# A change to a kernel

A Trainium2 kernel in raw Bass. Each change is traced through the code before it is run; then its result is given, and at the end why.

## The inputs

From the reference program:

~~~python
D_MODEL = 1024
BATCH = 1
SEQ = 512
DEPTH = 1
DEC_BATCH = 8
DEC_SEQ = 4
PAST_LEN = 2048
PAGE_SIZE = 128
LRU_WIDTH = D_MODEL // 2
LRU_BLOCKS = 8
LRU_BLOCK_W = LRU_WIDTH // LRU_BLOCKS
CONV_W = 4
RG_C = 8.0
ATTN_WIDTH = D_MODEL - LRU_WIDTH
HEAD_DIM = 64
N_HEADS = ATTN_WIDTH // HEAD_DIM
IDX_HEADS = 8
IDX_DIM = 64
TOPK_MAX = 256
QBLOCK = 128
D_FF = 4 * D_MODEL
ROPE_THETA = 10000.0
EPS = 1e-6
PROJ_SIZES = (LRU_WIDTH, LRU_WIDTH, ATTN_WIDTH, ATTN_WIDTH, ATTN_WIDTH, IDX_HEADS * IDX_DIM, IDX_DIM, IDX_HEADS)
D_IN_PROJ = sum(PROJ_SIZES)
kernel_name = 'hymba_rglru_dsa_step'
_drawn_inputs = setup_inputs
def setup_inputs(seed: int = 0) -> dict:
    key = jax.random.key(seed)
    ks = jax.random.split(key, 24)
    n_pages = PAST_LEN // PAGE_SIZE
    n_pool = (DEC_BATCH * n_pages * 5) // 4
    nrm = lambda k, shape, s: jax.random.normal(k, shape, jnp.float32) * s
    page_table = jax.random.permutation(ks[0], n_pool)[:DEC_BATCH * n_pages].reshape(DEC_BATCH, n_pages).astype(jnp.int32)
    u = jax.random.uniform(ks[1], (DEPTH, LRU_WIDTH), jnp.float32, 0.9, 0.999)
    a0 = u ** (1.0 / RG_C)
    lam = jnp.log(a0 / (1.0 - a0))
    return {
        'x_prompt': nrm(ks[2], (BATCH, SEQ, D_MODEL), 1.0),
        'x_sample': nrm(ks[3], (DEC_BATCH, DEC_SEQ, D_MODEL), 1.0),
        'cache_k': nrm(ks[4], (DEPTH, n_pool, PAGE_SIZE, N_HEADS, HEAD_DIM), 1.0),
        'cache_v': nrm(ks[5], (DEPTH, n_pool, PAGE_SIZE, N_HEADS, HEAD_DIM), 1.0),
        'cache_kidx': nrm(ks[6], (DEPTH, n_pool, PAGE_SIZE, IDX_DIM), 1.0),
        'state_h': nrm(ks[7], (DEPTH, DEC_BATCH, LRU_WIDTH), 0.5),
        'state_conv': nrm(ks[8], (DEPTH, DEC_BATCH, CONV_W - 1, LRU_WIDTH), 1.0),
        'page_table': page_table,
        'g_pre_mix': 1.0 + nrm(ks[9], (DEPTH, D_MODEL), 0.02),
        'w_in': nrm(ks[10], (DEPTH, D_MODEL, D_IN_PROJ), D_MODEL ** -0.5),
        'conv_w': nrm(ks[11], (DEPTH, CONV_W, LRU_WIDTH), CONV_W ** -0.5),
        'conv_b': nrm(ks[12], (DEPTH, LRU_WIDTH), 0.01),
        'w_a': nrm(ks[13], (DEPTH, LRU_BLOCKS, LRU_BLOCK_W, LRU_BLOCK_W), LRU_BLOCK_W ** -0.5),
        'b_a': nrm(ks[14], (DEPTH, LRU_WIDTH), 0.01),
        'w_i': nrm(ks[15], (DEPTH, LRU_BLOCKS, LRU_BLOCK_W, LRU_BLOCK_W), LRU_BLOCK_W ** -0.5),
        'b_i': nrm(ks[16], (DEPTH, LRU_WIDTH), 0.01),
        'lam': lam,
        'w_out': nrm(ks[17], (DEPTH, D_MODEL, D_MODEL), D_MODEL ** -0.5),
        'g_post_mix': 1.0 + nrm(ks[18], (DEPTH, D_MODEL), 0.02),
        'g_pre_ffn': 1.0 + nrm(ks[19], (DEPTH, D_MODEL), 0.02),
        'w_ff1': nrm(ks[20], (DEPTH, D_MODEL, D_FF), D_MODEL ** -0.5),
        'w_ff2': nrm(ks[21], (DEPTH, D_FF, D_MODEL), D_FF ** -0.5),
        'g_post_ffn': 1.0 + nrm(ks[22], (DEPTH, D_MODEL), 0.02),
    }
def setup_inputs(seed=0):
    import zlib
    import numpy as np
    out = dict(_drawn_inputs(seed))
    spreads = {}
    factors = {'b_a': 22.439, 'b_i': 8.0, 'g_post_mix': 10.704, 'g_pre_ffn': 39.181, 'g_post_ffn': 58.803}
    for name, (base, spread) in spreads.items():
        noise = np.random.default_rng([zlib.crc32(name.encode()), seed]).standard_normal(out[name].shape)
        drawn = base * np.exp(spread * noise) if base else spread * noise
        out[name] = __import__('jax').numpy.asarray(drawn.astype(out[name].dtype))
    for name, factor in factors.items():
        out[name] = (out[name] * factor).astype(out[name].dtype)
    return out
~~~

## The kernel

This version passes the check below. Parts that the changes do not touch are left out, as marked.

~~~python
from contextlib import ExitStack
import concourse.bass as bass
from concourse import mybir
P = 128
F32 = mybir.dt.float32
F32R = mybir.dt.float32r
I32 = mybir.dt.int32
ALU = mybir.AluOpType
ACT = mybir.ActivationFunctionType
AX_X = mybir.AxisListType.X
D_MODEL = 1024
SEQ = 512
# ... lines 13 to 15 left out
NT = SEQ + NS
HALF = NT // 2
# ... lines 18 to 25 left out
KT = D_MODEL // P
# ... lines 27 to 43 left out
SCALE = HD ** -0.5
IDX_SCALE = (HD ** -0.5) * (NH ** -0.5)
G_PRE_MIX, G_POST_MIX, G_PRE_FFN, G_POST_FFN = 0, 8, 16, 24
CONV_W0, CONV_B, B_A, B_I, LAM, H0, CONV0 = 32, 48, 52, 56, 60, 64, 96
NPAR = 192
E_QI, E_KW, E_Q, E_K, E_V, E_XL, E_GATE, E_WO, E_MIX = 0, 8, 10, 18, 26, 31, 39, 47, 63
PIECE = KT * P
AHEAD = 3
# ... lines 52 to 57 stand in the diff
SECOND = ("M6", "M5", "M7", "M4", "M3")
def done(name, j):
    if name in ("M1", "M2"):
        return 2 * j + (1 if name == "M1" else 2)
    return 2 * HT + 5 * j + SECOND.index(name) + 1
def added(name, j):
# ... lines 64 to 78 stand in the diff
SLOTS = 4
V_ORDER = (4, 0, 1, 2, 3)
MID_VALUES = 19
NH_ORDER = (4, 5, 6, 7, 0, 1, 2, 3)
OUT_ORDER = ((0, 1, 2, 3, 4, 5, 6, 7), (0, 4, 5, 6, 7, 1, 2, 3))
CHUNKS = 4
CHUNK = PAST // CHUNKS
ROW = CHUNK + NS
def build(nc, xT_d, par_d, w_in_d, w_value_d, w_kw_d, w_out_d, w_mlp_d, wgate_d, ck_d, cv_d, ci_d, steps_d, pages_d,
          ident_d, rope_d, causal_d, ind_d, newmask_d, keyoff_d, yT_d, kT_d, v_d, kiT_d, lru_d):
    with ExitStack() as ctx:
# ... lines 90 to 93 left out
        bank = [ctx.enter_context(nc.psum_tensor(f"bank{i}", [P, 512], F32)) for i in range(8)]
# ... lines 95 to 104 left out
        wring = region("wring", [P, 2, 4096])
        arena = region("arena", [P, 17872])
        scp = region("scp", [P, 1152])
# ... lines 108 to 111 left out
        h_rest = over("h_rest", [P, 2 * FT, HALF], "arena", 0)
        value3 = over("value3", [P, 2 * KT, HALF], "regM", 0)
        value4 = over("value4", [P, KT, HALF], "lx", NT)
        raw_at = (("scp", 0), ("wring", 4096), ("wring", 4096 + PIECE), ("wring", 0))
        hi_at = (("qbd", 0), ("wring", 4096 + 2 * PIECE), ("wring", 4096 + 3 * PIECE), ("wring", PIECE))
        w_raw = [over(f"w_raw{s}", [P, PIECE], *raw_at[s], dt=F32) for s in range(4)]
        w_lo = [over(f"w_lo{s}", [P, PIECE], *raw_at[s]) for s in range(4)]
        w_hi = [over(f"w_hi{s}", [P, PIECE], *hi_at[s]) for s in range(4)]
# ... lines 120 to 122 left out
        x_hi = [over(f"x_hi{m}", [P, KT, P], "wring", 4096 + m * PIECE) for m in range(CT)]
        x_lo = [over(f"x_lo{m}", [P, KT, P], "wring", m * PIECE) for m in range(CT)]
        mix_lo = over("mix_lo", [P, KT, NT], "regM", 0)
        mix_low = over("mix_low", [P, CT, NT], "arena", 12960)
        mix_high = [over("mix_high0", [P, CT, HALF], "lx", NT), over("mix_high1", [P, CT, HALF], "arena", 3 * 2048)]
        wo_at = [("qbd", 0)] + [("arena", m * PIECE) for m in range(6)] + [("arena", 17864 - PIECE)]
        wo_hi = [over(f"wo_hi{m}", [P, KT, P], *wo_at[m]) for m in range(KT)]
        def mix_hi(k, hf):
            return mix_low[:, k, hf * HALF:(hf + 1) * HALF] if k < CT else mix_high[hf][:, k - CT, :]
# ... lines 132 to 137 left out
        wgate = region("wgate", [P, 2, CT, P])
        ident = sb("ident", [P, P])
        averager = sb("averager", [P, P])
        causal = sb("causal", [P, P])
        ind = sb("ind", [P, GRP, P])
        ind_r = sb("ind_r", [P, GRP, P], F32R)
        wT = sb("wT", [NS, GRP, P])
        wm = sb("wm", [P, GRP, NS])
        newmask = sb("newmask", [P, NS])
        par = sb("par", [P, NPAR])
        keyoff = sb("keyoff", [P, 1])
# ... lines 149 to 155 stand in the diff
        s3_at = [("wring", 2 * PIECE + BLOCK), ("kw_diag", 0), ("wring", 5 * PIECE + BLOCK)]
        places = {"S2": a11_at, "S4": a12_at, "S3": s3_at, "A22": a22_at, "S1": s1_at}
        b_raw = {b: [over(f"{b}_raw{i}", [P, BLOCK], *at, dt=F32) for i, at in enumerate(ats)] for b, ats in places.items()}
        b_lo = {b: [over(f"{b}_lo{i}", [P, BLOCK], *at) for i, at in enumerate(ats)] for b, ats in places.items()}
        hi_places = {"S2": [("qbd", 0), ("wring", 6 * PIECE + BLOCK)], "S1": [("qbd", BLOCK), ("wring", 0)],
                     "S3": [("wring", 4 * PIECE), ("wring", BLOCK)], "S4": [("wring", 4 * PIECE + BLOCK), ("wring", PIECE)],
# ... lines 162 to 167 stand in the diff
        top = sb("top", [P, TOPK_S])
        least = sb("least", [P, 1])
        counts = sb("counts", [P, 2])
        counts4 = sb("counts4", [NS, CHUNKS, 2])
        room4 = sb("room4", [NS, CHUNKS])
        room = sb("room", [P, 1])
        pack = sb("pack", [P, CT, 36])
        sp = sb("sp", [P, 8 * CT])
# ... lines 176 to 197 left out
        at = 0
        def carve(n):
            nonlocal at
            at += n
            return arena[:, at - n:at]
# ... lines 203 to 212 left out
        work_p = arena[:, at:at + 1152]
# ... lines 214 to 228 left out
        xcs = [lx[:, i * NT:(i + 1) * NT] for i in range(2)]
        gi, ga, dd, aa = (lx[:, i * NT:(i + 1) * NT] for i in range(2, 6))
        rstd = lx[:, 0:NT]
        relu_t = lx[:, 5 * NT:6 * NT].rearrange("p (s t) -> p s t", s=2)
        def by_tiles(place, n):
            return place.rearrange("p (k t) -> p k t", t=HALF)[:, 0:n, :]
        h_all = by_tiles(arena[:, 0:2 * FT * HALF], 2 * FT)
        h11, h22, h12, h21 = (h_all[:, i * HT:(i + 1) * HT, :] for i in range(4))
# ... lines 237 to 242 stand in the diff
        def h_hi(k):
            part, c = (hn_hi, hn_lo)[k // KT % 2], half_cols[k // HT]
            return part[:, k % KT, c]
        half_cols = [slice(hf * HALF, (hf + 1) * HALF) for hf in range(2)]
        def roots_before(name):
            return sum(b is not None for n, banks in NORMS[:NORM[name]] for b in banks)
        w_tile = [[wring[:, s, m * PIECE:(m + 1) * PIECE].rearrange("p (k c) -> p k c", k=KT) for m in range(CT)] for s in range(2)]
        w_value = wring[:, 1, :].rearrange("p (k c) -> p k c", k=KT)
# ... lines 251 to 349 left out
        piece_in = [sem(f"piece_in{s}") for s in range(4)]
# ... lines 351 to 354 left out
        w_hi_rd = sem("w_hi_rd")
        w_lo_rd = sem("w_lo_rd")
        piece_mm = sem("piece_mm")
        mlp_ev = sem("mlp_ev")
        prod_mm = sem("prod_mm")
# ... lines 360 to 363 left out
        t_rd = sem("t_rd")
        w_sum_rd = sem("w_sum_rd")
        a11_in = [sem(f"a11_in{i}") for i in range(2)]
        late_in = [sem(f"late_in{i}") for i in range(2)]
        s1_base = [sem(f"s1_base{i}") for i in range(2)]
        s3_base = [sem(f"s3_base{i}") for i in range(2)]
# ... lines 370 to 375 left out
        act_step = sem("act_step")
        pool_step = sem("pool_step")
        def a_block(name, j):
            return w_mlp_d[j + (HT if name in ("A21", "A22") else 0)][:, slice(0, BLOCK) if name in ("A11", "A21") else slice(BLOCK, PIECE)]
        def value_hi(name, k):
            return {"T1": hn_hi[:, k, half_cols[1]], "T2": hn_hi[:, KH + k, half_cols[1]], "T3": value3[:, k, :],
                    "B22": value3[:, KT + k, :], "T4": value4[:, k, :]}[name]
        def value_lo(name, k):
# ... lines 384 to 391 stand in the diff
            slot = TILE_SLOT[block]
            src = w_out_d[(block - OUT0) * CT:(block - OUT0 + 1) * CT] if block >= OUT0 else w_in_d[block * CT:(block + 1) * CT]
            for m in tiles:
                eng.dma_start(wring[:, slot, m * PIECE:(m + 1) * PIECE], src[m]).then_inc(w_in[slot][m], 16)
        @block.sync
        def _(eng):
            for i in range(4):
                c = slice(i * 2 * NT, (i + 1) * 2 * NT)
# ... lines 400 to 410 left out
            eng.dma_start(wgate[:, :, :, :], wgate_d).then_inc(const_in, 16)
            load_tiles(eng, Q, range(CT))
            page_regs = [eng.alloc_register(f"page{b4}") for b4 in range(4)]
            def stream(s, slot, landed, table, freed, uses):
                eng.load(page_regs, steps[0:1, bass.ds(s * 4, 4)])
# ... lines 416 to 418 left out
                for b4 in range(4):
                    eng.dma_start(slot[:, b4, :], table[bass.ds(page[b4], 1), :, :].rearrange("a p c -> p (a c)")).then_inc(landed, 16)
# ... lines 421 to 424 left out
            def index_keys(j):
                eng.load(page_regs, steps[0:1, j * 4:(j + 1) * 4])
# ... lines 427 to 442 left out
            values(0, 0, k_mm, KSTEPS - 3)
            values(1, 1, k_mm, KSTEPS - 1)
            values(2, 2, k_mm, KSTEPS)
            values(3, 3, st_tr, 5)
            with eng.Fori(0, KSTEPS // SLOTS - 1) as i:
                for j in range(SLOTS):
                    values(i * SLOTS + (SLOTS + j), j, v_mm, i * SLOTS + (j + 1))
# ... lines 450 to 456 stand in the diff
            eng.wait_ge(gemm_mm, E_WO + 13)
            piece(1, 1)
            piece(2, 2)
            eng.wait_ge(gemm_mm, E_WO + 16)
            piece(3, 3)
            for n in range(4, HT):
# ... lines 463 to 469 stand in the diff
                    load("S3", 1)
            eng.wait_ge(prod_mm, done("M2", 12))
# ... lines 472 to 486 stand in the diff
                    load("S1", j + 3)
                    eng.wait_ge(prod_mm, done("M7", j))
                    load("S3", j + 3)
# ... lines 490 to 496 stand in the diff
            eng.wait_ge(prod_mm, done("M3", HT - 1))
            piece(3, FT + 3)
            for i in range(4, 2 * FT):
                eng.wait_ge(piece_mm, i - 3)
                piece(i % 4, FT + i % FT)
            for k in range(KT):
                eng.wait_ge(y_rd, KT + k + 1)
# ... lines 504 to 509 left out
        @block.gpsimd
        def _(eng):
# ... lines 512 to 516 left out
            def gather(dst, rows, index, landed):
                eng.indirect_dma_start(dst, None, rows, bass.IndirectOffsetOnAxis(ap=index, axis=0)).then_inc(landed, 16)
# ... lines 519 to 523 left out
            def index_keys(first, last):
                for n in range(first, last):
# ... lines 526 to 557 left out
            for m in range(CT):
                eng.dma_start(wring[:, 0, m * PIECE:(m + 1) * PIECE], w_out_d[m]).then_inc(out_in[m], 16)
# ... lines 560 to 569 left out
            def sum1(n):
                eng.wait_ge(s1_base[n % 2], 16 * (n // 2 + 1))
                eng.dma_start(b_raw["S1"][place("S1", n)][:, :], a_block("A21", n), accum_op=ALU.add).then_inc(s1_in[n % 2], 16)
            def sum3(n):
                eng.wait_ge(neg_rd, n + 1)
                eng.dma_start(b_raw["S3"][place("S3", n)][:, :], a_block("A21", n), accum_op=ALU.add).then_inc(s3_in[n % 2], 16)
# ... lines 576 to 581 left out
        @block.scalar
        def _(eng):
# ... lines 584 to 597 left out
            def root_mean_square(norm):
# ... lines 599 to 601 left out
                for b, c in zip(NORMS[NORM[norm]][1], half_cols):
                    if b is not None:
                        nc.scalar.activation(out[:, c], bank[b][:, 0:HALF], ACT.Sqrt, bias=eps[:, 0:1]).then_inc(rms_rd, 1)
            root_mean_square("in")
            def rotary_tile(t, e, parts=P, scores=None):
                if t >= 2:
                    eng.wait_ge(rope_out, t - 1)
                for hf in range(2):
# ... lines 610 to 612 left out
                    c = slice(hf * HALF, (hf + 1) * HALF)
                    nc.scalar.copy(raw[0:parts, t % 2, c], src[0:parts, 0:HALF])
                    for q in range(parts // 32):
                        last = nc.scalar.copy(swp[32 * q:32 * q + 32, t % 2, c], src[32 * (q ^ 1):32 * (q ^ 1) + 32, 0:HALF])
                    if parts == HD:
                        last = nc.scalar.copy(kw[HD:HD + NH, c], src[HD:HD + NH, 0:HALF])
# ... lines 619 to 663 left out
            eng.dma_start(wring[:, 1, :], w_value_d).then_inc(w_value_in, 16)
# ... lines 665 to 675 left out
            def round_weights(block, m):
                eng.wait_ge(w_in[0][m], 16 * TILE_SLOT[:block + 1].count(0))
                if block == XL and m < 3:
                    eng.wait_ge(v_piece, m + 1)
                elif block == XL:
                    eng.wait_ge(gemm_mm, E_XL)
                nc.scalar.copy(x_hi[m][:, :, :], w_tile[0][m]).then_inc(x_hi_rd, 1)
            def lru_gates(c, u):
# ... lines 684 to 688 left out
                nc.scalar.activation((ga, gi)[gate][:, hf * HALF:(hf + 1) * HALF], bank[6 + u % 2][:, 0:HALF],
# ... lines 690 to 740 left out
            def recurrent_half(m, hf):
                src = gemm_out(E_XL + 2 * m + hf)
                if hf == 0:
                    nc.scalar.copy(xl[:, m, 3:3 + HALF], src[:, 0:HALF]).then_inc(gemm_ev, 1)
                else:
                    n = SEQ - HALF
                    nc.scalar.copy(xl[:, m, 3 + HALF:3 + SEQ], src[:, 0:n])
# ... lines 748 to 750 left out
            def gate_out(m, hf):
                src = gemm_out(E_GATE + 2 * m + hf)
                nc.scalar.copy(mixT[:, m, hf * HALF:(hf + 1) * HALF], src[:, 0:HALF]).then_inc(gemm_ev, 1)
            def gate_gelus():
# ... lines 755 to 757 left out
                for hf in range(2):
                    src = gemm_out(E_GATE + 6 + hf)
                    nc.scalar.activation(mixT[:, 3, half_cols[hf]], src[:, 0:HALF], ACT.Gelu_apprx_tanh).then_inc(gemm_ev, 1)
# ... lines 761 to 866 left out
            def mixer_out(hf, i):
# ... lines 868 to 870 left out
                nc.scalar.activation(oT[:, m, c], src[:, 0:HALF], ACT.Identity, scale=par[:, G_POST_MIX + m:G_POST_MIX + m + 1])
                nc.scalar.activation(sqT[:, m, c], src[:, 0:HALF], ACT.Square).then_inc(gemm_ev, 1)
# ... lines 873 to 875 left out
                    nc.scalar.activation(sqT[:, k, half_cols[hf]], xT[:, k, half_cols[hf]], ACT.Square).then_inc(sq_rd, 1)
            def round_input(hf, tiles_):
                for k in tiles_:
                    eng.wait_ge(hn_f, hf * KT + k + 1)
                    nc.scalar.copy(hn_hi[:, k, half_cols[hf]], hn_f32[hf][:, k, :]).then_inc(hn_hi_rd, 1)
            def round_piece(n):
                eng.wait_ge(piece_in[n % 4], 16 * (n // 4 + 1))
                if n >= 4:
# ... lines 884 to 890 stand in the diff
            for m in range(KT):
                mixer_out(0, m)
                if m == 0:
                    round_output_weights(3)
                    sample_heads_out()
                    round_output_weights(4)
                if m == 1:
                    nc.scalar.activation(root_eps[:, :], eps[:, :], ACT.Sqrt)
# ... lines 899 to 924 left out
            def keep_m1(j):
                eng.wait_ge(prod_mm, done("M1", j))
                nc.scalar.copy(m1[:, j, :], bank[2 * (j % 3)][:, 0:HALF]).then_inc(m1_rd, 1)
            def hidden(r, name, j):
                h = {"C11": h11, "C21": h21, "C22": h22, "C12": h12}[name][:, j, :]
# ... lines 930 to 933 left out
            def late_hidden(name, j):
                hidden(HT + 3 * j + ("C21", "C22", "C12").index(name), name, j)
            def negate(n):
                eng.wait_ge(s3_base[n % 2], 16 * (n // 2 + 1))
                a = b_raw["S3"][place("S3", n)][:, :]
                nc.scalar.activation(a, a, ACT.Identity, scale=-1.0).then_inc(neg_rd, 1)
            def round_values(name, first, last):
                for k in range(first, last):
                    if name == "B22":
                        eng.wait_ge(hn_f, 2 * KT)
                    else:
                        eng.wait_ge(t_rd, 4 * k + ("T1", "T2", "T3", "T4").index(name) + 1)
                    nc.scalar.copy(value_hi(name, k), value_f32(name, k)).then_inc(hn_hi_rd, 1)
# ... lines 947 to 952 stand in the diff
                    eng.wait_ge(prod_mm, done({"S2": "M6", "S3": "M7", "S1": "M5", "A22": "M4", "S4": "M3"}[name], n - 2))
                elif n == 1:
                    eng.wait_ge(prod_mm, done("M2", 13 if name == "S2" else 15))
                else:
                    eng.wait_ge(prod_mm, done("M2", 12 if name in ("S2", "S1") else 13))
                nc.scalar.copy(b_hi[name][n % 2][:, :], b_raw[name][place(name, n)][:, :]).then_inc(w_hi_rd, 1)
            def round_hidden(half, k):
                nc.scalar.copy(h_hi(k), h_all[:, hidden_tile_at(half, k), :]).then_inc(h_hi_rd, 1)
            def output(half, m):
                c = half_cols[half]
                eng.wait_ge(piece_mm, half * FT + 4 * m + 4)
                src = bank[m % 4]
                nc.scalar.activation(sqO[:, m, :], src[:, 0:HALF], ACT.Square)
                nc.scalar.activation(fT[:, m, c], src[:, 0:HALF], ACT.Identity, scale=par[:, G_POST_FFN + m:G_POST_FFN + m + 1]).then_inc(mlp_ev, 1)
            eng.wait_ge(state_stored, 16 * 4)
            for j in range(HT):
                if j in (3, 4):
                    residual_squares(1, range(3 * j - 9, 3 * j - 6))
# ... lines 971 to 977 stand in the diff
                if j == 7:
                    root_mean_square("x1")
                if j == 8:
                    negate(0)
                if 10 <= j < 14:
                    round_values("T2", j - 10, j - 9)
                    round_values("T1", j - 10, j - 9)
                if j == 12:
                    negate(1)
                if j == 14:
                    round_block("S2", 0)
                    round_block("S1", 0)
                    round_values("T3", 0, 2)
                if j == 15:
                    round_block("S3", 0)
                    round_values("T3", 2, KH)
                    round_block("S4", 0)
                if j >= 2:
                    hidden(j - 2, "C11", j - 2)
            round_values("T4", 0, KH)
            hidden(HT - 2, "C11", HT - 2)
            round_values("B22", 0, KH)
            hidden(HT - 1, "C11", HT - 1)
# ... lines 1001 to 1024 stand in the diff
            eng.wait_ge(prod_mm, done("M5", HT - 1))
            eng.wait_ge(h_rd, HT + 3 * (HT - 1) + 1)
            for k in range(HT, HT + KT):
                round_hidden(0, k)
            late_hidden("C22", HT - 1)
            round_last_piece(2)
            for k in range(HT + KT, FT):
# ... lines 1032 to 1034 left out
            for half in range(2):
                for i in range(FT):
# ... lines 1037 to 1041 left out
                    if n + AHEAD < 2 * FT:
                        round_last_piece(n + AHEAD)
# ... lines 1044 to 1049 left out
        @block.vector
        def _(eng):
# ... lines 1052 to 1119 left out
            for u in range(24):
                n, h = u // NH + 1, u % NH
                nk = P * (n + 1)
                acc = scp[:, SCP_AT[n]:SCP_AT[n] + nk]
# ... lines 1124 to 1131 left out
            for n in range(1, QB):
                last = scp[:, SCP_AT[n] + n * P:SCP_AT[n] + (n + 1) * P]
                link(vec.tensor_tensor(last, last, causal[:, :], ALU.add))
            link(vec.tensor_copy(work_p, scp[:, :]))
# ... lines 1136 to 1143 left out
            link(vec.tensor_tensor(work_p, work_p, scp[:, :], ALU.not_equal))
            vec.tensor_scalar(scp[:, :], work_p, -OUT_OF_REACH, OUT_OF_REACH, ALU.mult, ALU.add).then_inc(pmask_rd, 1)
# ... lines 1146 to 1158 left out
            def quarter(c):
                return slice(NS * c, NS * c + NS)
# ... lines 1161 to 1190 left out
            for c in range(1, CHUNKS):
                link(vec.tensor_tensor(room4[:, c:c + 1], room4[:, c - 1:c], counts4[:, c - 1, 1:2], ALU.subtract))
# ... lines 1193 to 1198 left out
            def rest_of_weights(n):
                m = n % CT
                eng.wait_ge(x_hi_rd, n + 1)
                vec.tensor_tensor(x_lo[m][:, :, :], w_tile[0][m], x_hi[m][:, :, :].bitcast(F32), ALU.subtract).then_inc(x_lo_rd, 1)
# ... lines 1203 to 1246 left out
            def sample_masked(n):
                g, c = n // 5, n % 5
                cols = slice(c * 512, min((c + 1) * 512, NKEY))
# ... lines 1250 to 1266 left out
            for n in range(KT):
                eng.wait_ge(nh_hi_rd, n + 1)
                k = NH_ORDER[n]
                vec.tensor_tensor(nh_lo[:, k, :], hnT[:, k, :], nh_hi(k).bitcast(F32), ALU.subtract).then_inc(nh_lo_rd, 1)
# ... lines 1271 to 1303 left out
            def masked(u):
                n, h = u // NH, u % NH
                nk = P * (n + 1)
                mask = causal[:, :] if n == 0 else scp[:, SCP_AT[n]:SCP_AT[n] + nk]
# ... lines 1308 to 1321 left out
            def rest_of_recurrent(c):
                eng.wait_ge(mix_hi_rd, c + 1)
                vec.tensor_tensor(mix_lo[:, c, :], mixT[:, c, :], mix_low[:, c, :].bitcast(F32), ALU.subtract).then_inc(mix_lo_rd, 1)
            def rest_of_heads(hf, m):
                c = half_cols[hf]
                eng.wait_ge(mix_hi_rd, CT + hf * CT + m + 1)
                vec.tensor_tensor(mix_lo[:, CT + m, c], mixT[:, CT + m, c], mix_high[hf][:, m, :].bitcast(F32), ALU.subtract).then_inc(mix_lo_rd, 1)
            def rest_of_output_weights(m):
                eng.wait_ge(wo_hi_rd, m + 1)
                vec.tensor_tensor(wo_lo(m)[:, :, :], w_tile[m // CT][m % CT], wo_hi[m][:, :, :].bitcast(F32), ALU.subtract).then_inc(wo_lo_rd, 1)
# ... lines 1332 to 1342 left out
                if u == 25:
                    rest_of_output_weights(0)
                if 32 <= u < 36:
                    rest_of_heads(0, u - 32)
            sample_out(1)
            for m in range(1, KT):
                rest_of_output_weights(m)
                if m >= CT:
# ... lines 1351 to 1357 stand in the diff
                eng.wait_ge(hn_hi_rd, hf * KT + k + 1)
                vec.tensor_tensor(hn_lo[:, k, c], hn_f32[hf][:, k, :], hn_hi[:, k, c].bitcast(F32), ALU.subtract).then_inc(hn_lo_rd, 1)
            def values(k):
# ... lines 1361 to 1372 stand in the diff
                    vec.tensor_tensor(value_lo(name, k), value_f32(name, k), value_hi(name, k).bitcast(F32), ALU.subtract).then_inc(hn_lo_rd, 1)
            def weights(name, n):
                return b_raw[name][place(name, n)][:, :]
            def s2(n):
                eng.wait_ge(a11_in[n % 2], 16 * (n // 2 + 1))
# ... lines 1378 to 1384 stand in the diff
                eng.wait_ge(w_hi_rd, split_block(name, n))
                vec.tensor_tensor(b_lo[name][place(name, n)][:, :], weights(name, n), b_hi[name][n % 2][:, :].bitcast(F32),
                                  ALU.subtract).then_inc(w_lo_rd, 1)
            def add(name, j):
                bank_of, dst, src = {"C11": ("M2", h11, m1), "U1": ("M6", h12, m1), "U2": ("M7", h22, h12), "T": ("M5", h12, h12),
                                     "C21": ("M4", h21, h22), "C22": ("M5", h22, h22), "C12": ("M3", h12, h12)}[name]
                eng.wait_ge(prod_mm, done(bank_of, j))
                if name == "C11":
# ... lines 1393 to 1397 left out
                vec.tensor_tensor(dst[:, j, :], b[:, 0:HALF], src[:, j, :], ALU.add).then_inc(c_rd, 1)
            def sum_of_squares(hf, landed, counts, first=1, last=KT, order=OUT_ORDER[0]):
                c, total = half_cols[hf], order[0]
                for k in range(first, last):
                    eng.wait_ge(landed, counts + k + 1)
# ... lines 1403 to 1449 left out
            def normalized_input(hf, k):
# ... lines 1451 to 1454 left out
                vec.scalar_tensor_tensor(out=hn_f32[hf][:, k, :], in0=xT[:, k, c], scalar=par[:, G_PRE_FFN + k:G_PRE_FFN + k + 1],
                                         in1=rstd[:, c], op0=ALU.mult, op1=ALU.mult).then_inc(hn_f, 1)
            def rest_of_hidden(half, k):
                at = hidden_tile_at(half, k)
                eng.wait_ge(h_hi_rd, half * FT + k + 1)
                vec.tensor_tensor(h_rest[:, at, :], h_all[:, at, :], h_hi(k).bitcast(F32), ALU.subtract).then_inc(h_lo_rd, 1)
            def rest_of_last_piece(i):
                eng.wait_ge(w_hi_rd, SPLIT + i + 1)
                vec.tensor_tensor(w_lo[i % 4][:, :], w_raw[i % 4][:, :], w_hi[i % 4][:, :].bitcast(F32), ALU.subtract).then_inc(w_lo_rd, 1)
# ... lines 1464 to 1480 left out
            sum_of_squares(1, gemm_ev, E_WO + KT, first=6, order=OUT_ORDER[1])
            rest_of_piece(2)
            for j in range(HT):
# ... lines 1484 to 1492 left out
                if j == 3:
                    for k in range(6, KT):
                        residual(1, k)
                    sum_of_squares(1, sq_rd, KT, first=1, last=4)
                if j == 4:
                    sum_of_squares(1, sq_rd, KT, first=4, last=KT)
                if j == 6:
                    s2(0)
                    s4(0)
                if j == 7:
                    inverse_rms("x1")
                if 7 <= j < 11:
# ... lines 1505 to 1511 stand in the diff
                    rest_of_values("T1", j - 9, j - 8)
                if j == 13:
                    rest_of_block("S2", 0)
                    rest_of_block("S1", 0)
                    rest_of_values("T3", 0, 2)
                if j == 14:
                    rest_of_block("S3", 0)
                    rest_of_values("T3", 2, KH)
                    rest_of_block("S4", 0)
                if j == 15:
                    rest_of_values("T4")
            add("C11", HT - 1)
            for j in range(HT):
# ... lines 1525 to 1529 left out
                    s2(n)
                if j >= 1:
                    add("C12", j - 1)
                else:
                    rest_of_values("B22")
                if n < HT:
                    s4(n)
                rest_of_block("A22", j)
# ... lines 1538 to 1551 stand in the diff
            add("C22", HT - 1)
            for k in range(HT, HT + KT):
                rest_of_hidden(0, k)
            add("C12", HT - 1)
            rest_of_last_piece(2)
            for k in range(HT + KT, FT):
                rest_of_hidden(0, k)
            for half in range(2):
                for i in range(FT):
# ... lines 1561 to 1568 left out
                    if n + AHEAD < 2 * FT:
                        rest_of_last_piece(n + AHEAD)
# ... lines 1571 to 1576 left out
        @block.tensor
        def _(eng):
            pe = nc.tensor
            def mean_square(norm, squares, k, first=0):
                for b, c in zip(NORMS[NORM[norm]][1], half_cols):
                    if b is not None:
                        ins = pe.matmul(bank[b][:, 0:HALF], averager[:, :], squares[:, k, c], start=(k == first), stop=(k == KT - 1))
# ... lines 1584 to 1588 left out
            def product(e, hf, lhs, rhs, parts=P, ready=None, middle=None):
                slot_free(e)
                for k in range(KT):
                    if ready:
                        ready(k)
                    ins = pe.matmul(bank[e % 4][0:parts, 0:HALF], lhs(k), rhs[:, k, hf * HALF:(hf + 1) * HALF],
# ... lines 1595 to 1601 left out
            def weights(block, m):
                slot = TILE_SLOT[block]
                if block == OUT0:
                    eng.wait_ge(out_in[m], 16)
                    return w_tile[slot][m]
                eng.wait_ge(w_in[slot][m], 16 * TILE_SLOT[:block + 1].count(slot))
                return w_tile[slot][m]
            eng.wait_ge(averager_rd, 1)
            def squares_in(first, last):
                for i in range(first, last):
                    eng.wait_ge(sq_pair, i + 1)
                    mean_square("in", hnT, 2 * i + 1, first=1)
# ... lines 1614 to 1641 left out
            for u in range(0, 24, 2):
# ... lines 1643 to 1646 left out
                elif u == 2:
                    eng.wait_ge(wm_rd, 1)
                for hh in range(2):
                    half = slice(HD * hh, HD * hh + HD)
# ... lines 1651 to 1681 left out
            def key_scores(s):
# ... lines 1683 to 1686 left out
                elif s == 0:
# ... lines 1688 to 1694 left out
            def lru_gate(c, u):
# ... lines 1696 to 1703 left out
                pe.matmul(bank[6 + n % 2][:, 0:HALF], wgate[:, u // 2, c, :], xcs[c % 2][:, hf * HALF:(hf + 1) * HALF],
                          start=True, stop=True).then_inc(lg_mm, 1)
            def half_product(block, e, hf, m, middle=None):
                w = weights(block, m)
# ... lines 1708 to 1716 left out
            def value_tile(i):
                j, e = V_ORDER[i], E_V + i
                slot_free(e)
                for k in range(KT):
# ... lines 1721 to 1726 left out
                    if j < 4 and k % 2 == 1:
                        if k == KT - 1:
                            ins.then_inc(gemm_mm, 1)
                        elif i == 4:
# ... lines 1731 to 1747 left out
            def sample_mask(n):
                g, c = n // 5, n % 5
                cols = slice(c * 512, min((c + 1) * 512, NKEY))
# ... lines 1751 to 1753 left out
                elif n >= 2:
                    eng.wait_ge(sm_ev, n - 1)
                rows = slice(NS * min(c, 3), NS * min(c, 3) + NS)
                taken = smask[rows, 0:CHUNK] if c < 4 else smask[rows, CHUNK:ROW]
                pe.matmul(bank[4 + n % 2][:, 0:cols.stop - cols.start], ind_r[rows, g, :], taken, start=True, stop=True).then_inc(sm_mm, 1)
            def sample_transposes(n):
# ... lines 1760 to 1764 left out
                elif n == 5:
                    eng.wait_ge(sm_ev, 10)
                elif n > 5:
                    eng.wait_ge(st_ev, n)
                elif n >= 2:
# ... lines 1770 to 1794 left out
            def split_product(e, hf, m, p, passes, first, last):
# ... lines 1796 to 1798 left out
                for n in range(KT):
                    k = NH_ORDER[n]
                    for name in passes:
# ... lines 1802 to 1804 left out
                        ins = pe.matmul(bank[e % 4][:, 0:HALF], lhs, rhs, start=(first and n == 0 and name == passes[0]),
                                        stop=(last and n == KT - 1 and name == passes[-1]))
                    yield ins
            def split_half(block, first_e, m, hf, middle=None):
                p, e = (block - XL) * CT + m, first_e + 2 * m + hf
# ... lines 1810 to 1877 left out
            def att_scores(w_):
# ... lines 1879 to 1883 left out
                for hh in range(2):
                    half = slice(HD * hh, HD * hh + HD)
                    pe.matmul(bank[2 + hh][:, 0:P * (n + 1)], qT[half, m, n * P:(n + 1) * P], kT[half, m, 0:P * (n + 1)],
                              start=True, stop=True).then_inc(pa_s, 1)
            def att_transposes(u):
# ... lines 1889 to 1892 left out
                elif u == 0:
# ... lines 1894 to 1909 left out
            for u in range(ATT_UNITS + 5):
# ... lines 1911 to 1918 left out
                elif u % 3 == 1 and MID_VALUES + 1 + u // 3 < KSTEPS:
# ... lines 1920 to 1930 left out
            def mean_of_output(norm, sums):
                eng.wait_ge(sum_rd, sums)
                for b in NORMS[NORM[norm]][1]:
                    if b is not None:
                        pe.matmul(bank[b][:, 0:HALF], averager[:, :], sqO[:, 0, :], start=True, stop=True).then_inc(ssq_mm, 1)
            def mean_of_sum(norm, sums, total=0):
                eng.wait_ge(sum_rd, sums)
                for b, c in zip(NORMS[NORM[norm]][1], half_cols):
                    if b is not None:
                        ins = pe.matmul(bank[b][:, 0:HALF], averager[:, :], sqT[:, total, c], start=True, stop=True)
                ins.then_inc(ssq_mm, 1)
            def mixer_product(e, hf, m, opening):
# ... lines 1943 to 1945 left out
                for k in range(KT):
                    if opening and (hf, k) == (0, 0):
                        eng.wait_ge(mix_lo_rd, CT)
                    elif opening and k >= CT:
# ... lines 1950 to 1952 left out
                    for n, (lhs, rhs) in enumerate(passes):
                        ins = pe.matmul(bank[e % 4][:, 0:HALF], lhs, rhs, start=(k == 0 and n == 0), stop=(k == KT - 1 and n == 2))
# ... lines 1955 to 1964 left out
            def three_passes(out, s, rhs_hi, rhs_lo, first, last, ready=None):
                passes = ((w_hi, rhs_hi), (w_hi, rhs_lo), (w_lo, rhs_hi))
                for k in range(KT):
                    if ready:
                        ready(k)
                    for i, (lhs, rhs) in enumerate(passes):
                        ins = pe.matmul(out, lhs[s][:, k * P:(k + 1) * P], rhs(k), start=(first and k == 0 and i == 0),
                                        stop=(last and k == KT - 1 and i == 2))
                return ins
            def product(b, lhs_hi, lhs_lo, rhs_hi, rhs_lo, ready=None):
                for k in range(KH):
                    at = slice(k * P, (k + 1) * P)
                    if ready:
                        ready(k)
                    for i, (lhs, rhs) in enumerate(((lhs_hi, rhs_hi), (lhs_hi, rhs_lo), (lhs_lo, rhs_hi))):
                        ins = pe.matmul(bank[b][:, 0:HALF], lhs[:, at], rhs(k), start=(k == 0 and i == 0), stop=(k == KH - 1 and i == 2))
                ins.then_inc(prod_mm, 1)
            def first_product(second, j):
                s, c = j % 4, half_cols[0]
                cols = slice(BLOCK * second, BLOCK * second + BLOCK)
                if second:
# ... lines 1986 to 1994 stand in the diff
                block, value = {"M6": ("S2", "T2"), "M5": ("S1", "T1"), "M7": ("S3", "T3"), "M4": ("A22", "T4"), "M3": ("S4", "B22")}[name]
                eng.wait_ge(w_lo_rd, split_block(block, j))
                if j == 0:
                    eng.wait_ge(hn_lo_rd, split_value(value))
                q = 5 * j + SECOND.index(name) - 8
                if q >= 0:
                    eng.wait_ge(c_rd, added(("U1", "C22", "U2", "C21", "C12")[q % 5], q // 5))
                else:
                    eng.wait_ge(m1_rd, HT)
                    eng.wait_ge(c_rd, added("C11", HT - (1 if q > -6 else 2)))
                product(late_bank(name, j), b_hi[block][j % 2][:, :], b_lo[block][place(block, j)][:, :], lambda k: value_hi(value, k),
                        lambda k: value_lo(value, k))
            def output_tile(half, m, s):
                for p in range(4):
                    eng.wait_ge(w_lo_rd, m * 4 + (SPLIT + half * FT + p + 1))
# ... lines 2010 to 2012 left out
                    three_passes(bank[s][:, 0:HALF], p, lambda k: h_hi(p * KT + k), lambda k: h_rest[:, hidden_tile_at(half, p * KT + k), :],
# ... lines 2014 to 2022 left out
            for j in range(HT):
                late_product("M6", j)
                late_product("M5", j)
# ... lines 2026 to 2039 left out
def kernel(x_prompt, x_sample, cache_k, cache_v, cache_kidx, state_h, state_conv, page_table, g_pre_mix, w_in, conv_w,
# ... lines 2041 to 2063 left out
    w2 = a["w2"][0].reshape(4, KT, P, KT, P).transpose(3, 0, 2, 1, 4).reshape(FT, P, PIECE)
    w_mlp = np.concatenate([w1, w2], axis=0)
    w_kw = wi[:, 3072:3144].reshape(KT, P, 72).transpose(1, 0, 2)
    wgate = np.zeros((P, 2, CT, P), f4)
    for n, w in enumerate((a["w_a"][0], a["w_i"][0])):
        for j in range(8):
            o = HD * (j % 2)
            wgate[o:o + HD, n, j // 2, o:o + HD] = w[j]
# ... lines 2072 to 2088 left out
    arrays = {
        "xT": xT, "par": par, "w_in": w_in_tiles, "w_value": blocks(part["v"], 512)[0], "w_kw": w_kw, "w_out": blocks(a["w_out"][0], P),
        "w_mlp": w_mlp, "wgate": wgate,
# ... lines 2092 to 2113 left out
~~~

## The check

Each version is built for the chip and then run in the instruction-level simulator with its race detector on. The run must end, and the outputs must be finite and agree with the reference within bounds. A version can fail by a data race, a semaphore race, a deadlock, NaN or inf, wrong values, a read of memory that it has not written, or a refusal by the build. The simulator fills memory that was never written with NaN and refuses most reads of bytes that still belong to an earlier tile.

## Change 1, to the kernel above

~~~diff
--- before.py
+++ after.py
@@ -52,6 +52,7 @@
 HT = FT // 2
 KH = KT // 2
 BLOCK = PIECE // 2
+WHOLE = range(3, 10)
 LATE = ("S2", "S1", "S3", "S4", "A22")
 SUMS = ("S2", "S4")
 VALUES = ("T2", "T1", "T3", "T4", "B22")
@@ -64,15 +65,17 @@
     return j + 1 if name == "C11" else HT + 6 * j + ("U1", "U2", "T", "C21", "C22", "C12").index(name) + 1
 def late_bank(name, j):
     return (6 + 5 * j + SECOND.index(name)) % 8
+def split_tiles(j):
+    return sum(i not in WHOLE for i in range(j + 1))
 def split_block(name, n):
-    return HT + 5 * n + LATE.index(name) + 1
+    return split_tiles(HT - 1) + 5 * n + LATE.index(name) + 1
 def summed(name, n):
     return 2 * n + SUMS.index(name) + 1
 def split_value(name, k=KH - 1):
     at = VALUES.index(name)
     return KT + (2 * k + at + 1 if at < 2 else KH * at + k + 1)
 HIDDEN = 4 * HT
-SPLIT = 6 * HT
+SPLIT = 5 * HT + split_tiles(HT - 1)
 SCP_AT = {1: 0, 2: 256, 3: 640}
 KSTEPS = GRP * NPG
 ATT_UNITS = QB * NH
@@ -149,7 +152,7 @@
         pages = sb("pages", [P, 4, NPG // 2], I32)
         row_i = sb("row_i", [P, 4, NPG // 2], I32)
         kw_diag = region("kw_diag", [P, KT * 72])
-        a11_at = [("wring", 3 * PIECE), ("scp", 0)]
+        a11_at = [("wring", 3 * PIECE), ("scp", 0), ("wgate", BLOCK)]
         a12_at = [("wgate", 0), ("scp", BLOCK), ("wring", 7 * PIECE)]
         a22_at = [("wring", 3 * PIECE + BLOCK), ("wring", 7 * PIECE + BLOCK)]
         s1_at = [("wring", 2 * PIECE), ("wgate", BLOCK), ("wring", 5 * PIECE)]
@@ -162,6 +165,8 @@
                      "A22": [("wring", 6 * PIECE), ("wring", PIECE + BLOCK)]}
         b_hi = {b: [over(f"{b}_hi{i}", [P, BLOCK], *at) for i, at in enumerate(ats)] for b, ats in hi_places.items()}
         def place(name, n):
+            if name == "S2":
+                return 2 if n == HT - 1 else n % 2
             return n % len(places[name])
         wkw = kw_diag[:, :].rearrange("p (k c) -> p k c", k=KT)
         m8 = sb("m8", [P, 3, 8])
@@ -237,6 +242,8 @@
         m1 = h21
         hn_f32 = [by_tiles(arena[:, 12960 - KT * HALF:12960], KT), h22[:, 0:KT, :]]
         t2 = h22[:, KT:KT + KH, :]
+        t1 = h22[:, KT + KH:HT, :]
+        t4 = h12[:, 0:KH, :]
         sqO = by_tiles(lx[:, NT:NT + KT * HALF], KT)
         def hidden_tile_at(half, k):
             return (k if half == 0 else 2 * HT + k) if k < HT else (3 * HT if half == 0 else HT) + k - HT
@@ -384,8 +391,8 @@
             return {"T1": hn_lo[:, k, half_cols[1]], "T2": hn_lo[:, KH + k, half_cols[1]], "T3": value3[:, KH + k, :],
                     "B22": value3[:, KT + KH + k, :], "T4": value4[:, KH + k, :]}[name]
         def value_f32(name, k):
-            first, second = hn_f32
-            return {"T1": first[:, k, :], "T2": t2[:, k, :], "T3": second[:, k, :], "B22": second[:, KH + k, :], "T4": first[:, KH + k, :]}[name]
+            second = hn_f32[1]
+            return {"T1": t1[:, k, :], "T2": t2[:, k, :], "T3": second[:, k, :], "B22": second[:, KH + k, :], "T4": t4[:, k, :]}[name]
         block = ctx.enter_context(nc.Block())
         N_CONST = 8
         def load_tiles(eng, block, tiles):
@@ -450,7 +457,7 @@
             def piece(s, n):
                 eng.dma_start(w_raw[s][:, :], w_mlp_d[n]).then_inc(piece_in[s], 16)
             def load(name, n):
-                block, landed = {"S2": ("A11", a11_in), "S4": ("A12", late_in), "A22": ("A22", late_in), "S1": ("A22", s1_base), "S3": ("A11", s3_base)}[name]
+                block, landed = {"S2": ("A11", a11_in), "S4": ("A12", late_in), "A22": ("A22", piece_in[2:]), "S1": ("A22", s1_base), "S3": ("A11", s3_base)}[name]
                 eng.dma_start(b_raw[name][place(name, n)][:, :], a_block(block, n)).then_inc(landed[n % 2], 16)
             eng.wait_ge(pa_m, ATT_UNITS)
             piece(0, 0)
@@ -463,7 +470,7 @@
                 eng.wait_ge(prod_mm, done("M2", n - 4))
                 piece(n % 4, n)
                 if n == 4:
-                    for name in ("S1", "S3", "S2", "S4", "A22"):
+                    for name in ("S1", "S3", "S2", "S4"):
                         load(name, 0)
                 if n == 6:
                     load("S1", 1)
@@ -472,15 +479,19 @@
             load("S2", 1)
             load("S4", 1)
             eng.wait_ge(prod_mm, done("M2", 14))
-            load("A22", 1)
+            load("A22", 0)
             eng.wait_ge(w_sum_rd, summed("S2", 0))
             load("S1", 2)
             load("S3", 2)
-            for j in range(HT):
+            for j in range(HT - 2):
                 eng.wait_ge(prod_mm, done("M6", j))
+                if j == 0:
+                    load("A22", 1)
                 if j + 2 < HT:
+                    load("S4", j + 2)
+                    if j + 2 == HT - 1:
+                        eng.wait_ge(prod_mm, done("M5", j))
                     load("S2", j + 2)
-                    load("S4", j + 2)
                 if j + 3 < HT:
                     eng.wait_ge(w_sum_rd, summed("S2", j + 1))
                     eng.wait_ge(prod_mm, done("M5", j))
@@ -490,7 +501,9 @@
                 if j + 2 < HT:
                     eng.wait_ge(prod_mm, done("M4", j))
                     load("A22", j + 2)
+            eng.wait_ge(prod_mm, done("M5", HT - 2))
             piece(0, FT)
+            eng.wait_ge(prod_mm, done("M6", HT - 1))
             piece(1, FT + 1)
             eng.wait_ge(prod_mm, done("M4", HT - 1))
             piece(2, FT + 2)
@@ -884,7 +897,7 @@
                     eng.wait_ge(prod_mm, done("M2", n - 4))
                 nc.scalar.copy(w_hi[n % 4][:, :], w_raw[n % 4][:, :]).then_inc(w_hi_rd, 1)
             def round_last_piece(i):
-                eng.wait_ge(piece_in[i % 4], 16 * (4 + i // 4 + 1))
+                eng.wait_ge(piece_in[i % 4], 16 * ((HT // 4 if i % 4 < 2 else HT // 4 + HT // 2) + i // 4 + 1))
                 if i >= 4:
                     eng.wait_ge(piece_mm, i - 3)
                 nc.scalar.copy(w_hi[i % 4][:, :], w_raw[i % 4][:, :]).then_inc(w_hi_rd, 1)
@@ -947,6 +960,8 @@
             def round_block(name, n):
                 if name == "S3":
                     eng.wait_ge(s3_in[n % 2], 16 * (n // 2 + 1))
+                elif name == "A22":
+                    eng.wait_ge(piece_in[2 + n % 2], 16 * (HT // 4 + n // 2 + 1))
                 else:
                     eng.wait_ge(w_sum_rd, summed("S2" if name in ("S1", "S2") else "S4", n))
                 if n >= 2:
@@ -971,7 +986,7 @@
                 if j == 5:
                     residual_squares(1, range(6, KT))
                 keep_m1(j)
-                if j + AHEAD < HT:
+                if j + AHEAD < HT and j + AHEAD not in WHOLE:
                     round_piece(j + AHEAD)
                 if j == 0:
                     root_mean_square("mix1")
@@ -1001,24 +1016,25 @@
             for j in range(HT):
                 n = j + 1
                 round_block("A22", j)
+                if n == HT:
+                    round_last_piece(0)
                 if j >= 1:
                     late_hidden("C21", j - 1)
                 if n < HT:
                     round_block("S2", n)
+                    round_block("S1", n)
                 if j + 2 < HT:
                     negate(j + 2)
                 if j >= 1:
                     late_hidden("C22", j - 1)
                 if n < HT:
-                    round_block("S1", n)
+                    round_block("S3", n)
+                else:
+                    round_last_piece(1)
                 if j >= 1:
                     late_hidden("C12", j - 1)
                 if n < HT:
-                    round_block("S3", n)
                     round_block("S4", n)
-                else:
-                    round_last_piece(0)
-                    round_last_piece(1)
                 eng.wait_ge(h_rd, j + 1)
                 round_hidden(0, j)
             late_hidden("C21", HT - 1)
@@ -1351,7 +1367,7 @@
                     rest_of_heads(1, m - CT)
             eng.wait_ge(x_again, 16)
             def rest_of_piece(n):
-                eng.wait_ge(w_hi_rd, n + 1)
+                eng.wait_ge(w_hi_rd, split_tiles(n))
                 vec.tensor_tensor(w_lo[n % 4][:, :], w_raw[n % 4][:, :], w_hi[n % 4][:, :].bitcast(F32), ALU.subtract).then_inc(w_lo_rd, 1)
             def rest_of_input(hf, k):
                 c = half_cols[hf]
@@ -1361,12 +1377,12 @@
                 b11, b21 = (hn_f32[0][:, i + k, :] for i in (0, KH))
                 b12, b22 = (hn_f32[1][:, i + k, :] for i in (0, KH))
                 eng.wait_ge(hn_f, KT + 2 * k + 2)
-                vec.tensor_tensor(b11, b12, b11, ALU.subtract).then_inc(t_rd, 1)
+                vec.tensor_tensor(t1[:, k, :], b12, b11, ALU.subtract).then_inc(t_rd, 1)
                 eng.wait_ge(t_rd, 4 * k + 1)
-                vec.tensor_tensor(t2[:, k, :], b22, b11, ALU.subtract).then_inc(t_rd, 1)
+                vec.tensor_tensor(t2[:, k, :], b22, t1[:, k, :], ALU.subtract).then_inc(t_rd, 1)
                 vec.tensor_tensor(b12, b12, b22, ALU.subtract).then_inc(t_rd, 1)
                 eng.wait_ge(t_rd, 4 * k + 2)
-                vec.tensor_tensor(b21, b21, t2[:, k, :], ALU.subtract).then_inc(t_rd, 1)
+                vec.tensor_tensor(t4[:, k, :], b21, t2[:, k, :], ALU.subtract).then_inc(t_rd, 1)
             def rest_of_values(name, first=0, last=KH):
                 for k in range(first, last):
                     eng.wait_ge(hn_hi_rd, split_value(name, k))
@@ -1378,7 +1394,7 @@
                 eng.wait_ge(s1_in[n % 2], 16 * (n // 2 + 1))
                 vec.tensor_tensor(weights("S2", n), weights("S1", n), weights("S2", n), ALU.subtract).then_inc(w_sum_rd, 1)
             def s4(n):
-                eng.wait_ge(late_in[n % 2], 32 * (n // 2 + 1))
+                eng.wait_ge(late_in[n % 2], 16 * (n // 2 + 1))
                 eng.wait_ge(w_sum_rd, summed("S2", n))
                 vec.tensor_tensor(weights("S4", n), weights("S4", n), weights("S2", n), ALU.subtract).then_inc(w_sum_rd, 1)
             def rest_of_block(name, n):
@@ -1505,7 +1521,7 @@
                     normalized_input(1, j - 7)
                     normalized_input(1, KH + j - 7)
                     values(j - 7)
-                if j + AHEAD < HT:
+                if j + AHEAD < HT and j + AHEAD not in WHOLE:
                     rest_of_piece(j + AHEAD)
                 if 9 <= j < 13:
                     rest_of_values("T2", j - 9, j - 8)
@@ -1538,14 +1554,15 @@
                 if n < HT:
                     rest_of_block("S2", n)
                     rest_of_block("S1", n)
-                    rest_of_block("S3", n)
+                else:
+                    rest_of_last_piece(0)
                 add("U1", j)
                 if n < HT:
+                    rest_of_block("S3", n)
                     rest_of_block("S4", n)
                 add("U2", j)
                 add("T", j)
                 if n == HT:
-                    rest_of_last_piece(0)
                     rest_of_last_piece(1)
                 rest_of_hidden(0, j)
             add("C21", HT - 1)
@@ -1986,9 +2003,19 @@
                     if j >= 3:
                         eng.wait_ge(c_rd, added("C11", j - 3))
                 else:
-                    eng.wait_ge(w_lo_rd, j + 1)
+                    if j in WHOLE:
+                        eng.wait_ge(piece_in[s], 16 * (j // 4 + 1))
+                    else:
+                        eng.wait_ge(w_lo_rd, split_tiles(j))
                     if j >= 3:
                         eng.wait_ge(m1_rd, j - 2)
+                if j in WHOLE:
+                    for k in range(KH):
+                        at = slice(BLOCK * second + k * P, BLOCK * second + (k + 1) * P)
+                        ins = pe.matmul(bank[2 * (j % 3) + second][:, 0:HALF], w_raw[s][:, at], hn_f32[0][:, KH * second + k, :],
+                                        start=(k == 0), stop=(k == KH - 1))
+                    ins.then_inc(prod_mm, 1)
+                    return
                 product(2 * (j % 3) + second, w_hi[s][:, cols], w_lo[s][:, cols], lambda k: hn_hi[:, KH * second + k, c],
                         lambda k: hn_lo[:, KH * second + k, c], (lambda k: eng.wait_ge(hn_lo_rd, KH * second + k + 1)) if j == 0 else None)
             def late_product(name, j):
~~~

### Trace

1. The hunks in order:
- `WHOLE`=3..9, `split_tiles`, and new `split_block` and `SPLIT`.
- A third S2 home at wgate+512, with a `place` rule that uses it only for n=15.
- Views `t1` (h22[12:16]) and `t4` (h12[0:4]); `value_f32` follows them.
- A22 loads signal `piece_in[2:]` instead of `late_in`.
- Sync loads are reordered; its loop shrinks to `range(HT - 2)`; the waits before `piece(0, FT)` and `piece(1, FT+1)` change.
- `round_last_piece` and A22 rounding get new counts. `round_piece` and `rest_of_piece` skip WHOLE.
- Scalar and Vector late loops are reordered. `values` writes `t1` and `t4`; `s4` waits 16, not 32.
- PE multiplies WHOLE pieces directly as `w_raw` × `hn_f32[0]`.

2. Sizes: D_FF=4096 gives FT=32, HT=16. KT=8, KH=4, PIECE=1024, BLOCK=512, HALF=272. Do the split counts agree? Pieces 0,1,2 give 1,2,3 and pieces 10..15 give 4..9, so `split_tiles(10)`=4 and `split_tiles(15)`=9. S2(0) is count 10, A22(15) is 9+75+5=89, and SPLIT is 80+9=89. Last piece 0 waits for 90. Scalar issues S2,S1 then S3,S4 for n=0, afterwards A22(j),S2,S1,S3,S4 per trip. Vector uses the same order, with `add("U1", j)` between S1 and S3. The counts match LATE.

3. Are WHOLE operands legal and ready? `w_raw` is declared `dt=F32`; `hn_f32` is written in fp32 and viewed from arena. Both operands are unrounded fp32, and the output is the same 272-column bank. M1(3) waits `piece_in[3]`>=16, M1(4) waits `piece_in[0]`>=32, M1(9) waits `piece_in[1]`>=48. M2(j) follows M1(j) on PE, so one wait serves both. `hn_f32[0]` was finished before `hn_lo_rd` reached 8, which the j=0 products require. The slices `BLOCK*second + k*P` and `KH*second + k` name the same contraction tiles as the split form.

4. Can anything refill or overwrite those operands early? Sync issues piece n only after `done("M2", n - 4)`, so raw slot reuse waits for PE itself. `hn_f32[0]` is arena 10784..12960. The old T1 and T4 overwrote it; the new ones do not. h22 is 4352..8704, so t1 is 7616..8704; h12 starts at 8704, so t4 is 8704..9792. Neither meets 10784. `hn_f32[1]` is 4352..6528 and t2 is 6528..7616, also disjoint. The later U1 writes of h12 tiles 7 upward wait on M6, after all M1/M2 in the PE's program order. Some arena carvings are left out; the visible weights and `mix_high1` end at 7232 below t1.

5. Are `t1` and `t4` consumed before the h buffers are written? The arithmetic is unchanged: t1=b12-b11, t2=b22-t1, then b12-b22, t4=b21-t2. The read of t1 waits `t_rd`>=4k+1 and the read of t2 waits 4k+2. T1 remainders are taken by j=12 on Vector. T4 remainders finish at j=15, after Scalar's roundings through `hn_hi_rd`. `add("U1", 0)` writing h12[0] comes later on Vector, as does U2 writing h22. Closed by the wait of `add("U1", 0)` on `c_rd` for `added("C11", HT - 1)`, whose add Vector issues after `rest_of_values("T4")`.

6. Could sharing `piece_in[2]` and `[3]` let the wrong load satisfy a wait? Slot 2 receives pieces 2,6,10,14: 64. A22(0) is issued after M2(14), which needed piece 14, and waits for 80. Slot 3 receives 3,7,11,15; A22(1) is issued after M6(0), past M2(15), and also waits for 80. A22(j+2) follows M4(j), which consumed A22(j). Eight loads each bring the counts to 192, so final pieces 2 and 3 wait 16*(12+1)=208. Pieces 0 and 1 wait 80. These agree with `HT // 4 + HT // 2`.

7. For S4, `late_in` now has one load per n. S4(n+2) is issued after M6(n). M6(n) needs the S2(n) remainder, which Vector makes after `s4(n)` has waited; so two loads cannot fill one wait. Its third home was last held by S4(n-1), read by M3(n-1), which precedes M6(n). Loading S4 before S2 is ordered.

8. S2(15) goes to wgate 512..1024. S1 places cycle by 3, so S1(13) was the last occupant. At j=13 sync waits M5(13) before this load, and M5(13) is its final reader. wgate has 2*4*128=1024 elements, so it fits. S2(15) is still signalled on `a11_in[1]`, as `s2(15)` expects. Sync trips j=0..13 issue every remaining S2, S4 and A22 load through 15; the removed trips issued none.

9. Is the early `piece(0, FT)` safe? It fills scp 0..1024. S2(13) was the last in scp 0; S4(13) was the last in scp 512, read by M3(13). M5(14) follows both. Its hi goes to qbd, last read by M6(14) and M5(14): closed by that same wait. Piece 1 fills wring 4096..5120, whose S3 and S4 hi for n=14 were read by M7(14) and M3(14). Its hi region 6144..7168 held A22 hi(14) and S2 hi(15); M6(15) closes the latter. Piece 2 still waits M4(15).

10. Does the new order lock? On Scalar trip 15, A22(15) precedes last piece 0, which needs M5(14); S1(14) was split in trip 13. Piece 1 needs M6(15), whose S2(15) was split in trip 14. Vector waits for last piece 0 before U1(15), but M5(14) and M6(15) do not wait for U1(15): M6(15) has q=67, requiring U2(13). In a middle trip, S3(n) after U1(j) needs M6(j), already supplied. Negation of j+2 after S1(n) depends on the same `w_sum_rd` as S2(n). No cycle appears.

11. The riskiest new access is the direct WHOLE read of `hn_f32[0]`, closed by moving T1 and T4 to `t1` and `t4`. Next is the early scp refill, closed by `done("M5", HT - 2)`. The unseen arena carvings are the remaining uncertainty. The forecast is a pass.

Verdict before the run: it passes the check (chance of passing: 85 in 100).

### Result

The version passed the check. It also gave the right result on a Trainium2 chip.

## Why change 1 passed

A near version failed with a semaphore race:

~~~text
SemaphoreRace: SP (I-1229) increments semaphore 219:piece_in0 from 64 to 80 and is not ordered after Activation (I-2749)'s wait for it >= 64, which can be met by SP (I-1222) (incremented it to 64) and also by this update: on hardware the wait may pass after either.
~~~

From that version to this one:

~~~diff
--- before.py
+++ after.py
@@ -458,5 +458,5 @@
                 eng.dma_start(w_raw[s][:, :], w_mlp_d[n]).then_inc(piece_in[s], 16)
             def load(name, n):
-                block, landed = {"S2": ("A11", a11_in), "S4": ("A12", late_in), "A22": ("A22", piece_in), "S1": ("A22", s1_base), "S3": ("A11", s3_base)}[name]
+                block, landed = {"S2": ("A11", a11_in), "S4": ("A12", late_in), "A22": ("A22", piece_in[2:]), "S1": ("A22", s1_base), "S3": ("A11", s3_base)}[name]
                 eng.dma_start(b_raw[name][place(name, n)][:, :], a_block(block, n)).then_inc(landed[n % 2], 16)
             eng.wait_ge(pa_m, ATT_UNITS)
@@ -476,10 +476,9 @@
                     load("S1", 1)
                     load("S3", 1)
-            load("A22", 0)
             eng.wait_ge(prod_mm, done("M2", 12))
             load("S2", 1)
             load("S4", 1)
             eng.wait_ge(prod_mm, done("M2", 14))
-            load("A22", 1)
+            load("A22", 0)
             eng.wait_ge(w_sum_rd, summed("S2", 0))
             load("S1", 2)
@@ -487,4 +486,6 @@
             for j in range(HT - 2):
                 eng.wait_ge(prod_mm, done("M6", j))
+                if j == 0:
+                    load("A22", 1)
                 if j + 2 < HT:
                     load("S4", j + 2)
@@ -897,5 +898,5 @@
                 nc.scalar.copy(w_hi[n % 4][:, :], w_raw[n % 4][:, :]).then_inc(w_hi_rd, 1)
             def round_last_piece(i):
-                eng.wait_ge(piece_in[i % 4], 16 * ((HT // 4 if i % 4 >= 2 else HT // 4 + HT // 2) + i // 4 + 1))
+                eng.wait_ge(piece_in[i % 4], 16 * ((HT // 4 if i % 4 < 2 else HT // 4 + HT // 2) + i // 4 + 1))
                 if i >= 4:
                     eng.wait_ge(piece_mm, i - 3)
@@ -961,5 +962,5 @@
                     eng.wait_ge(s3_in[n % 2], 16 * (n // 2 + 1))
                 elif name == "A22":
-                    eng.wait_ge(piece_in[n % 2], 16 * (HT // 4 + n // 2 + 1))
+                    eng.wait_ge(piece_in[2 + n % 2], 16 * (HT // 4 + n // 2 + 1))
                 else:
                     eng.wait_ge(w_sum_rd, summed("S2" if name in ("S1", "S2") else "S4", n))
~~~

The easiest place to break was A22's sharing of a semaphore with the first-layer pieces, which a rounding wait on Activation still counts.

The near version put A22 on `piece_in` and ran `load("A22", 0)` straight after piece 15, whose last wait is `done("M2", 11)`. Pieces 0, 4, 8 and 12 bring `piece_in0` to 64, and A22(0) takes it to 80. That is the message's pair: piece 12 (I-1222) and A22(0) (I-1229). The wait for 64 is `round_piece(12)`, in Activation's trip j=9. M2(11) proves only that `round_piece(11)` and `keep_m1(8)` ran, both in trip 8, so nothing orders the increment after that wait, or after piece 12's increment to 64, which the wait counts.

Here A22(0) uses `piece_in[2]` after `done("M2", 14)`. PE waits `w_lo_rd`>=`split_tiles(14)`=8, Vector waits `w_hi_rd`, and Activation increments that after its wait for piece 14. A22(1) uses `piece_in[3]` after M6(0), which follows M2(15), so `round_piece(15)` is past.

The rule comes from the message. The DMA page agrees: with two DMAs in flight on one semaphore, early engine completions of the second can fill the first's count.

The trace in hindsight. The forecast was right. Step 6 decided it: "A22(0) is issued after M2(14), which needed piece 14", and A22(1) after M6(0), past M2(15). It leaves the chain PE, `w_lo_rd`, Vector, `w_hi_rd`, Activation unstated, but that chain is printed.

Recounted: 64, then 80, eight A22 loads to 192, final waits 208 and 80. `SPLIT` is 89. t1 is 7616..8704, t4 8704..9792, `hn_f32[0]` 10784..12960. M6(15) has q=67, which names U2(13). All agree with the code. Two remarks in the trace are inexact, and neither changes the forecast. Step 4 says that the visible weights end at 7232, but `wo_at` also puts `wo_hi[7]` at arena 16840..17864, which meets none of t1, t4 and `hn_f32[0]`. Step 10 says that the negation of j+2 depends on the same `w_sum_rd` as S2(n), but S3(j+2) is loaded after `summed("S2", j)`, one S2 sum earlier, and for j >= 1 also after M7(j-1).

Step 4 rested partly on left-out arena carvings. The pass settles that doubt and step 10's lock question for the simulator; the chip's right result agrees.

To carry over. When a DMA stream is moved onto a semaphore that another stream has used, and the waits there do not count the loads of both together (as `s4`'s old wait for 32 did), check that its first load is issued only after the increments that the earlier stream's last wait on that semaphore counts, or after a chain through the engine holding that wait; an earlier tile's completed product proves neither.
